# A change to a kernel

A Trainium2 kernel in raw Bass. Each change is traced through the code before it is run; then its result is given, and at the end why.

## The inputs

From the reference program:

~~~python
D_MODEL = 1024
BATCH = 1
SEQ = 512
DEPTH = 1
HEAD_DIM = 64
D_MIX = D_MODEL
N_FOX = (3 * D_MIX // 8) // HEAD_DIM
N_MOBA = (3 * D_MIX // 8) // HEAD_DIM
D_FOX = N_FOX * HEAD_DIM
D_MOBA = N_MOBA * HEAD_DIM
D_LRU = D_MIX - D_FOX - D_MOBA
LRU_GROUP = HEAD_DIM
N_LRU_GROUPS = D_LRU // LRU_GROUP
N_OUT_HEADS = D_MIX // HEAD_DIM
Q_BLOCK = 128
MOBA_BLOCK = 256
MOBA_TOPK = 3
MOBA_Q_CHUNK = 64
CONV_WIDTH = 4
LRU_C = 8.0
D_FF = -(-8 * D_MODEL // (3 * 256)) * 256
ALPHA = (2 * DEPTH) ** 0.25
BETA = (8 * DEPTH) ** -0.25
LN_EPS = 1e-5
RMS_EPS = 1e-6
NEG = -1e30
IN_SIZES = [D_FOX, D_FOX, D_FOX, N_FOX,
            D_MOBA, D_MOBA, D_MOBA,
            D_LRU, D_LRU]
N_IN = sum(IN_SIZES)
IN_SPLITS = [int(s) for s in np.cumsum(IN_SIZES)[:-1]]
kernel_name = "hymba_fox_moba_rglru_deepnorm"
~~~

The reference program's inputs, by name, type and shape:

~~~text
x: float32 [1, 512, 1024]
w_in: float32 [1, 1024, 2822]
b_fgate: float32 [1, 6]
conv_w: float32 [1, 4, 256]
conv_b: float32 [1, 256]
w_rgate: float32 [1, 4, 64, 64]
b_rgate: float32 [1, 256]
w_igate: float32 [1, 4, 64, 64]
b_igate: float32 [1, 256]
lru_lambda: float32 [1, 256]
out_norm_g: float32 [1, 1024]
w_out: float32 [1, 1024, 1024]
ln1_g: float32 [1, 1024]
ln1_b: float32 [1, 1024]
w_ffn_gate: float32 [1, 1024, 2816]
w_ffn_up: float32 [1, 1024, 2816]
w_ffn_down: float32 [1, 2816, 1024]
ln2_g: float32 [1, 1024]
ln2_b: float32 [1, 1024]
~~~

## The kernel

This version passes the check below.

~~~python
import math
from contextlib import ExitStack
import concourse.bass as bass
from concourse import mybir
def hymba_layer(nc, x, w_in, b_fgate, conv_w, conv_b, w_rgate, b_rgate, w_igate, b_igate, lru_lambda,
                out_norm_g, w_out, ln1_g, ln1_b, w_ffn_gate, w_ffn_up, w_ffn_down, ln2_g, ln2_b, out):
    F32 = mybir.dt.float32
    F32R = mybir.dt.float32r
    ALU = mybir.AluOpType
    ACT = mybir.ActivationFunctionType
    P = 128
    _, S, D = x.shape
    DC = D // P
    ST = S // P
    NFOX = b_fgate.shape[1]
    DH = w_rgate.shape[2]
    DLRU = conv_b.shape[1]
    DFOX = NFOX * DH
    DMOBA = D - DLRU - DFOX
    F = w_ffn_gate.shape[2]
    FT = F // P
    CW = conv_w.shape[1]
    H2 = S
    PAIRS = (DFOX + DMOBA) // P
    FOXP = DFOX // P
    MOBAP = DMOBA // P
    LT = DLRU // P
    YT = D // P
    ALPHA = 2 ** 0.25
    SCALE = 1.0 / math.sqrt(DH)
    BIG = 1e30
    LRU_C = 8.0
    LN_EPS = 1e-5
    RMS_EPS = 1e-6
    BN = 512
    C_FQ, C_FK, C_FV, C_FF = 0, DFOX, 2 * DFOX, 3 * DFOX
    C_MQ = C_FF + NFOX
    C_MK = C_MQ + DMOBA
    C_MV = C_MK + DMOBA
    C_LX = C_MV + DMOBA
    C_LG = C_LX + DLRU
    U_FF = 2 * LT
    U_QKV = U_FF + 1
    U_OUT = U_QKV + 3 * PAIRS
    U_FFN = U_OUT + YT
    U_DOWN = U_FFN + 2 * FT
    SLOTS = 4
    proj_col = [C_LX + P * t for t in range(LT)] + [C_LG + P * t for t in range(LT)] + [C_FF]
    for p in range(MOBAP):
        proj_col += [C_MQ + P * p, C_MK + P * p, C_MV + P * p]
    for p in range(FOXP):
        proj_col += [C_FQ + P * p, C_FK + P * p, C_FV + P * p]
    y_tile = [FOXP + MOBAP + t for t in range(LT)]
    y_tile += [FOXP + p for p in range(MOBAP)] + [p for p in range(FOXP)]
    NORMS = YT
    out_tiles = list(y_tile)
    assert max(-(-S // 256), 3) == 3
    ctx = ExitStack()
    common = ctx.enter_context(ExitStack())
    def sb(stack, name, shape, dt=F32):
        return stack.enter_context(nc.sbuf_tensor(name, shape, dt))
    def sem(name):
        return ctx.enter_context(nc.semaphore(name))
    raw = sb(common, "raw", [P, SLOTS, D])
    w_hi = sb(common, "w_hi", [P, SLOTS, D], F32R)
    w_lo = sb(common, "w_lo", [P, SLOTS, D], F32R)
    a_hi = sb(common, "a_hi", [P, DC, S], F32R)
    a_lo = sb(common, "a_lo", [P, DC, S], F32R)
    x_nat = sb(common, "x_nat", [P, ST, D])
    gb = sb(common, "gb", [P, 2, D])
    ident = sb(common, "ident", [P, P])
    stats = sb(common, "stats", [P, 2, D // BN, 6])
    mv = sb(common, "mv", [P, 2, 2])
    eps = sb(common, "eps", [P, 2])
    rstd_ln = sb(common, "rstd_ln", [P, 2])
    mix = ExitStack()
    q_hi = sb(mix, "q_hi", [P, 2, S], F32R)
    q_lo = sb(mix, "q_lo", [P, 2, S], F32R)
    k_hi = sb(mix, "k_hi", [P, 2, S], F32R)
    k_lo = sb(mix, "k_lo", [P, 2, S], F32R)
    vT = sb(mix, "vT", [P, S])
    vv = sb(mix, "vv", [P, ST, 2, 2 * DH], F32R)
    yraw = sb(mix, "yraw", [P, 2, S])
    otmp = sb(mix, "otmp", [DH, S])
    sq = sb(mix, "sq", [P, S])
    rstd = sb(mix, "rstd", [P, S])
    yn = sb(mix, "yn", [P, YT, S])
    mask = sb(mix, "mask", [P, S])
    blockmean = sb(mix, "blockmean", [P, P])
    gate_w = sb(mix, "gate_w", [P, 2 * LT, P])
    par_rows = sb(mix, "par_rows", [P, P])
    par = sb(mix, "par", [P, 32])
    lam = sb(mix, "lam", [P, 8, LT])
    fox_q = sb(mix, "fox_q", [P, 2, S], F32R)
    fox_g = sb(mix, "fox_g", [P, S], F32R)
    fox_k = sb(mix, "fox_k", [P, S], F32R)
    onehot = sb(mix, "onehot", [P, NFOX])
    bf = sb(mix, "bf", [NFOX, 1])
    nmax = sb(mix, "nmax", [P, 2])
    rsum = sb(mix, "rsum", [P, 2])
    rinv = sb(mix, "rinv", [P, 2])
    lru = ExitStack()
    xb = sb(lru, "xb", [P, LT, CW - 1 + S])
    ri = sb(lru, "ri", [P, 2, LT, S])
    xc = sb(lru, "xc", [P, LT, S])
    a_t = sb(lru, "a_t", [P, LT, S])
    th = sb(lru, "th", [P, LT, S])
    lg = sb(lru, "lg", [P, LT, S])
    lru.close()
    att = ExitStack()
    PT_STRIDE = S - P
    PT_COLS = (ST - 1) * PT_STRIDE + S
    pt_hi = sb(att, "pt_hi", [P, 2, PT_COLS], F32R)
    pt_lo = sb(att, "pt_lo", [P, 2, PT_COLS], F32R)
    smask = sb(att, "smask", [P, 2, S])
    prob = sb(att, "prob", [P, 2, S])
    att.close()
    mix.close()
    ffn = ExitStack()
    hid = sb(ffn, "hid", [P, FT * S])
    h_hi = sb(ffn, "h_hi", [P, SLOTS, S], F32R)
    h_lo = sb(ffn, "h_lo", [P, SLOTS, S], F32R)
    silu = sb(ffn, "silu", [P, 2, S])
    z = sb(ffn, "z", [P, 2, D])
    ffn.close()
    fg = yn[0:NFOX, 2:YT, :]
    psum = ctx.enter_context(nc.psum_tensor("psum", [P, 8, H2], F32))
    B_SCORE, B_TRANS, B_OUT = 2, 4, 6
    x_in = [sem(f"x_in{g}") for g in range(ST)]
    raw_in = [sem(f"raw_in{i}") for i in range(SLOTS)]
    par_in = sem("par_in")
    gate_in = sem("gate_in")
    gb_in = sem("gb_in")
    pad_made = sem("pad_made")
    ident_made = sem("ident_made")
    consts_made = sem("consts_made")
    pool_step = sem("pool_step")
    x_tr = sem("x_tr")
    x_hi_done = sem("x_hi_done")
    x_lo_done = sem("x_lo_done")
    w_hi_done = sem("w_hi_done")
    w_lo_done = sem("w_lo_done")
    unit_used = sem("unit_used")
    par_tr = sem("par_tr")
    par_done = sem("par_done")
    xb_done = sem("xb_done")
    conv_done = sem("conv_done")
    gates_mm = sem("gates_mm")
    gates_done = sem("gates_done")
    gelu_done = sem("gelu_done")
    decay_done = sem("decay_done")
    logexp_done = sem("logexp_done")
    log_decay_done = sem("log_decay_done")
    ff_read = sem("ff_read")
    fox_ready = sem("fox_ready")
    fox_q_done = sem("fox_q_done")
    lru_done = sem("lru_done")
    sq_done = sem("sq_done")
    ms_mm = sem("ms_mm")
    ms_read = sem("ms_read")
    yn_done = sem("yn_done")
    q_hi_done = sem("q_hi_done")
    k_hi_done = sem("k_hi_done")
    q_lo_done = sem("q_lo_done")
    k_lo_done = sem("k_lo_done")
    vT_done = sem("vT_done")
    v_tr = sem("v_tr")
    v_hi_done = sem("v_hi_done")
    v_lo_done = sem("v_lo_done")
    scores = sem("scores")
    masked = sem("masked")
    exps = sem("exps")
    probs = sem("probs")
    p_tr = sem("p_tr")
    pt_hi_done = sem("pt_hi_done")
    pt_lo_done = sem("pt_lo_done")
    pv_done = sem("pv_done")
    o_copied = sem("o_copied")
    half_added = sem("half_added")
    y_hi_done = sem("y_hi_done")
    y_lo_done = sem("y_lo_done")
    rows_mixed = sem("rows_mixed")
    sum_done = sem("sum_done")
    x1_done = sem("x1_done")
    x1_tr = sem("x1_tr")
    x1_hi_done = sem("x1_hi_done")
    x1_lo_done = sem("x1_lo_done")
    silu_done = sem("silu_done")
    hid_done = sem("hid_done")
    h_hi_done = sem("h_hi_done")
    h_lo_done = sem("h_lo_done")
    root_arg = sem("root_arg")
    root_done = sem("root_done")
    rstd_done = sem("rstd_done")
    var_done = sem("var_done")
    var_log = sem("var_log")
    rstd_ln_done = sem("rstd_ln_done")
    out_ready = sem("out_ready")
    out_stored = [sem("out_stored0"), sem("out_stored1")]
    rows_down = sem("rows_down")
    dve_step = sem("dve_step")
    w_in_v = w_in[0].rearrange("(c p) n -> p c n", p=P)
    gate_v = w_ffn_gate[0].rearrange("(c p) n -> p c n", p=P)
    up_v = w_ffn_up[0].rearrange("(c p) n -> p c n", p=P)
    x_v = x[0].rearrange("(t p) d -> p t d", p=P)
    out_v = out[0].rearrange("(t p) d -> p t d", p=P)
    def f32(ap):
        return ap.bitcast(F32)
    def unit(u):
        return u % SLOTS
    def score_no(p, i, h):
        return (p * ST + i) * 2 + h + 1
    def by_key(buf, h, i):
        row = buf[:, h, i * P:(i + 1) * P]
        return bass.AP(row.tensor, row.offset, [row.ap[0], [PT_STRIDE, i + 1], [1, P]])
    def blocks(bank, n):
        return psum[:, bank, 0:n * P].rearrange("p (j c) -> p j c", c=P)
    def heads(part):
        return vv[:, :, :, part * DH:(part + 1) * DH]
    def v_blocks():
        return psum[:, B_TRANS, :].rearrange("p (t h c) -> p t h c", t=ST, h=2)
    def wait_y(eng, n):
        if n < LT:
            eng.wait_ge(lru_done, n + 1)
        else:
            eng.wait_ge(half_added, 2 * (n - LT) + 2)
    R_CONV, R_CONVB, R_BR = 0, CW * LT, (CW + 1) * LT
    R_BI, R_LAM, R_G = R_BR + LT, R_BR + 2 * LT, R_BR + 3 * LT
    NPAR = R_G + YT
    PAR_DMAS = 7
    DOWN_TURNS = (FT - 6) // 4
    ATANH = [1.0 / (2 * n + 1) for n in range(1, 9)]
    block = ctx.enter_context(nc.Block())
    @block.sync
    def _(sp):
        def load(u, dst, src):
            if u >= SLOTS:
                sp.wait_ge(w_lo_done, u - SLOTS + 1)
            sp.dma_start(dst, src).then_inc(raw_in[unit(u)], 16)
        def by_chunk(u):
            return raw[:, unit(u), :].rearrange("p (c n) -> p c n", c=DC)
        W = D // ST
        for g in range(ST):
            sp.dma_start(x_nat[:, :, g * W:(g + 1) * W], x_v[:, :, g * W:(g + 1) * W]).then_inc(x_in[g], 16)
            if g == 0:
                load(0, by_chunk(0), w_in_v[:, :, proj_col[0]:proj_col[0] + P])
        for u in range(1, U_OUT):
            load(u, by_chunk(u), w_in_v[:, :, proj_col[u]:proj_col[u] + P])
        for n, m in enumerate(out_tiles):
            load(U_OUT + n, raw[:, unit(U_OUT + n), :], w_out[0, m * P:(m + 1) * P, :])
        with sp.Fori(0, FT // 2) as it:
            for k in range(4):
                u = U_FFN + k
                sp.wait_ge(w_lo_done, it * 4 + (u - SLOTS + 1))
                sp.dma_start(by_chunk(u), (gate_v, up_v)[k % 2][:, :, bass.ds(it * (2 * P) + (k // 2) * P, P)])\
                  .then_inc(raw_in[unit(u)], 16)
        for i, v in enumerate((ln2_g, ln2_b)):
            sp.wait_ge(x1_done, ST)
            sp.dma_start(gb[:, i, :], v[0].partition_broadcast(P)).then_inc(gb_in, 16)
        for f in range(FT):
            load(U_DOWN + f, raw[:, unit(U_DOWN + f), :], w_ffn_down[0, f * P:(f + 1) * P, :])
        for s in range(ST):
            sp.wait_ge(out_ready, s + 1)
            sp.dma_start(out_v[:, s, :], z[:, s % 2, :]).then_inc(out_stored[s % 2], 16)
        for b in range(2):
            sp.wait_ge(out_stored[b], 16 * (ST // 2))
    @block.gpsimd
    def _(pool):
        steps = [0]
        def settle(ins):
            steps[0] += 1
            ins.then_inc(pool_step, 1)
            pool.wait_ge(pool_step, steps[0])
        settle(nc.gpsimd.memset(ident[:, :], 0.0))
        nc.gpsimd.affine_select(out=ident[:, :], in_=ident[:, :], compare_op=ALU.not_equal, fill=1.0, base=0,
                                pattern=[[-1, P]], channel_multiplier=1).then_inc(ident_made, 1)
        settle(nc.gpsimd.memset(gate_w[:, :, :], 0.0))
        for g, w in enumerate((w_rgate, w_igate)):
            for t in range(LT):
                for b in range(2):
                    pool.dma_start(gate_w[b * DH:(b + 1) * DH, g * LT + t, b * DH:(b + 1) * DH],
                                   w[0, 2 * t + b, :, :]).then_inc(gate_in, 16)
        nc.gpsimd.memset(xb[:, :, 0:CW - 1], 0.0).then_inc(pad_made, 1)
        settle(nc.gpsimd.memset(eps[:, 0:1], RMS_EPS))
        settle(nc.gpsimd.memset(eps[:, 1:2], LN_EPS))
        settle(nc.gpsimd.memset(blockmean[:, :], 0.0))
        for b in range(2):
            settle(nc.gpsimd.memset(blockmean[b * DH:(b + 1) * DH, b * DH:(b + 1) * DH], 1.0 / DH))
        settle(nc.gpsimd.memset(mask[:, :], 0.0))
        settle(nc.gpsimd.affine_select(out=mask[:, S - P:S], in_=mask[:, S - P:S], compare_op=ALU.is_ge, fill=BIG,
                                       base=0, pattern=[[-1, P]], channel_multiplier=1))
        settle(nc.gpsimd.memset(onehot[:, :], 0.0))
        for b in range(4):
            settle(nc.gpsimd.affine_select(out=onehot[:, :], in_=onehot[:, :], compare_op=ALU.not_equal, fill=1.0,
                                           base=-32 * b, pattern=[[-1, NFOX]], channel_multiplier=1))
        settle(nc.gpsimd.memset(f32(fox_g[:, :]), 0.0))
        settle(nc.gpsimd.memset(f32(fox_k[:, :]), 0.0))
        for b, (buf, v) in enumerate(((fox_g, 1.0), (fox_g, 1.0), (fox_k, -1.0), (fox_k, -1.0))):
            ins = nc.gpsimd.memset(f32(buf[32 * b:32 * b + NFOX, :]), v)
            if b < 3:
                settle(ins)
        ins.then_inc(consts_made, 1)
        pool.wait_ge(fox_ready, 4)
        for p in range(MOBAP, PAIRS):
            pool.wait_ge(scores, score_no(p - 1, ST - 1, 1))
            for h in range(2):
                head = 2 * (p - MOBAP) + h
                nc.gpsimd.tensor_scalar(fox_q[:, h, :], f32(fox_g[:, :]), onehot[:, head:head + 1], None, ALU.mult)\
                  .then_inc(fox_q_done, 1)
    @block.scalar
    def _(act):
        for src, r, n in ((conv_w[0].rearrange("j (t p) -> (j t) p", p=P), R_CONV, CW * LT),
                          (conv_b[0].rearrange("(t p) -> t p", p=P), R_CONVB, LT),
                          (b_rgate[0].rearrange("(t p) -> t p", p=P), R_BR, LT),
                          (b_igate[0].rearrange("(t p) -> t p", p=P), R_BI, LT),
                          (lru_lambda[0].rearrange("(t p) -> t p", p=P), R_LAM, LT),
                          (out_norm_g[0].rearrange("(t p) -> t p", p=P), R_G, YT)):
            act.dma_start(par_rows[r:r + n, :], src).then_inc(par_in, 16)
        act.dma_start(bf[:, :], b_fgate[0].rearrange("(h a) -> h a", a=1)).then_inc(par_in, 16)
        def split_w(u, turn=0):
            act.wait_ge(raw_in[unit(u)], turn * 16 + 16 * (u // SLOTS + 1))
            if u >= SLOTS:
                act.wait_ge(unit_used, turn * 4 + (u - SLOTS + 1))
            nc.scalar.activation(w_hi[:, unit(u), :], raw[:, unit(u), :], ACT.Copy).then_inc(w_hi_done, 1)
        for c in range(DC):
            if c == 4:
                split_w(0)
            act.wait_ge(x_tr, c + 1)
            nc.scalar.activation(a_hi[:, c, :], psum[:, 2 + c % 6, :], ACT.Copy).then_inc(x_hi_done, 1)
        split_w(1)
        for i, v in enumerate((ln1_g, ln1_b)):
            act.dma_start(gb[:, i, :], v[0].partition_broadcast(P)).then_inc(gb_in, 16)
        for t in range(LT):
            split_w(t + 2)
            act.wait_ge(unit_used, t + 1)
            nc.scalar.activation(xb[:, t, CW - 1:], psum[:, t % 2, :], ACT.Copy).then_inc(xb_done, 1)
        for t in range(LT):
            split_w(LT + t + 2)
            act.wait_ge(unit_used, LT + t + 1)
            nc.scalar.activation(lg[:, t, :], psum[:, (LT + t) % 2, :], ACT.Gelu_apprx_tanh).then_inc(gelu_done, 1)
        act.wait_ge(gates_mm, 1)
        act.wait_ge(par_done, 1)
        for g in range(2):
            for t in range(LT):
                b = (R_BR, R_BI)[g] + t
                nc.scalar.activation(ri[:, g, t, :], psum[:, 2 + g * LT + t, :], ACT.Sigmoid,
                                     bias=par[:, b:b + 1]).then_inc(gates_done, 1)
        split_w(U_FF + 2)
        nc.scalar.activation(lam[:, 0, :], par[:, R_LAM:R_LAM + LT], ACT.Abs).then_inc(logexp_done, 1)
        act.wait_ge(logexp_done, 1)
        nc.scalar.activation(lam[:, 1, :], lam[:, 0, :], ACT.Exp, scale=-1.0).then_inc(logexp_done, 1)
        act.wait_ge(unit_used, U_FF + 1)
        act.wait_ge(par_in, 16 * PAR_DMAS)
        nc.scalar.activation(fg[:, 0, :], psum[0:NFOX, U_FF % 2, :], ACT.Abs, bias=bf[:, 0:1]).then_inc(logexp_done, 1)
        act.wait_ge(logexp_done, 3)
        nc.scalar.activation(fg[:, 1, :], fg[:, 0, :], ACT.Exp, scale=-1.0).then_inc(logexp_done, 1)
        split_w(U_QKV + 2)
        act.wait_ge(log_decay_done, 2)
        act.wait_ge(gates_done, LT)
        for t in range(LT):
            nc.scalar.activation(a_t[:, t, :], ri[:, 0, t, :], ACT.Exp, scale=lam[:, 6, t:t + 1]).then_inc(decay_done, 1)
            nc.scalar.activation(th[:, t, :], ri[:, 0, t, :], ACT.Tanh, scale=lam[:, 7, t:t + 1]).then_inc(decay_done, 1)
        act.wait_ge(root_arg, 1)
        nc.scalar.activation(th[:, :, :], th[:, :, :], ACT.Sqrt).then_inc(root_done, 1)
        nc.scalar.preload_act_table_set("natural_log_exp_and_others")
        def q_high(p, u):
            act.wait_ge(unit_used, u + 1)
            nc.scalar.activation(q_hi[:, p % 2, :], psum[:, u % 2, :], ACT.Copy, scale=-SCALE).then_inc(q_hi_done, 1)
        def k_high(p, u):
            act.wait_ge(unit_used, u + 1)
            nc.scalar.activation(k_hi[:, p % 2, :], psum[:, u % 2, :], ACT.Copy).then_inc(k_hi_done, 1)
        def v_copy(p, u):
            act.wait_ge(unit_used, u + 1)
            if p >= 1:
                act.wait_ge(v_tr, p)
            nc.scalar.activation(vT[:, :], psum[:, u % 2, :], ACT.Copy).then_inc(vT_done, 1)
        def square(n):
            wait_y(act, n)
            if n >= 1:
                act.wait_ge(ms_mm, n)
            nc.scalar.activation(sq[:, :], yraw[:, n % 2, :], ACT.Square).then_inc(sq_done, 1)
        def rms(n):
            act.wait_ge(ms_mm, n + 1)
            if n >= 1:
                act.wait_ge(yn_done, n)
            nc.scalar.activation(rstd[:, :], psum[:, B_OUT, :], ACT.Ln, bias=eps[:, 0:1]).then_inc(ms_read, 1)
            act.wait_ge(ms_read, n + 1)
            nc.scalar.activation(rstd[:, :], rstd[:, :], ACT.Exp, scale=-0.5).then_inc(rstd_done, 1)
        def rstd_rows(n, s):
            k = n * ST + s
            act.wait_ge(var_done, k + 1)
            r = rstd_ln[:, s % 2:s % 2 + 1]
            nc.scalar.activation(r, mv[:, s % 2, 1:2], ACT.Ln, bias=eps[:, 1:2]).then_inc(var_log, 1)
            act.wait_ge(var_log, k + 1)
            nc.scalar.activation(r, r, ACT.Exp, scale=-0.5).then_inc(rstd_ln_done, 1)
        def y_high(n):
            act.wait_ge(yn_done, n + 1)
            act.wait_ge(unit_used, U_OUT)
            nc.scalar.activation(a_hi[:, n, :], yn[:, n, :], ACT.Copy).then_inc(y_hi_done, 1)
        def exponentials(p, i):
            for h in range(2):
                n = score_no(p, i, h)
                act.wait_ge(masked, n)
                if n > 2:
                    act.wait_ge(p_tr, n - 2)
                nc.scalar.activation(prob[:, h, 0:(i + 1) * P], smask[:, h, 0:(i + 1) * P], ACT.Exp, scale=-1.0,
                                     bias=nmax[:, h:h + 1], accum_out=rsum[:, h:h + 1]).then_inc(exps, 1)
        def transposed_hi(p, i):
            for h in range(2):
                act.wait_ge(p_tr, score_no(p, i, h))
                if i == 0 and p >= 1:
                    act.wait_ge(pv_done, 2 * (p - 1) + h + 1)
                nc.scalar.activation(by_key(pt_hi, h, i), blocks(B_TRANS + h, i + 1), ACT.Copy).then_inc(pt_hi_done, 1)
        def attend(p, u):
            more = p + 1 < PAIRS
            if not more:
                y_high(0)
            act.wait_ge(v_tr, p + 1)
            if p >= 1:
                act.wait_ge(pv_done, 2 * p)
            nc.scalar.activation(heads(0), v_blocks(), ACT.Copy).then_inc(v_hi_done, 1)
            exponentials(p, 0)
            square(p + 1)
            split_w(u + 2)
            exponentials(p, 1)
            transposed_hi(p, 0)
            if not more:
                y_high(1)
                y_high(2)
            exponentials(p, 2)
            transposed_hi(p, 1)
            rms(p + 1)
            if more:
                q_high(p + 1, u)
            split_w(u + 3)
            exponentials(p, 3)
            transposed_hi(p, 2)
            if more:
                k_high(p + 1, u + 1)
                split_w(u + 4)
            else:
                y_high(3)
            transposed_hi(p, 3)
            if more:
                v_copy(p + 1, u + 2)
            for h in range(2):
                act.wait_ge(pv_done, 2 * p + h + 1)
                if 2 * p + h >= 1:
                    act.wait_ge(half_added, 2 * p + h)
                nc.scalar.activation(otmp[:, :], psum[DH:P, B_OUT + h, :], ACT.Copy).then_inc(o_copied, 1)
        act.wait_ge(consts_made, 1)
        q_high(0, U_QKV)
        split_w(U_QKV + 3)
        square(0)
        k_high(0, U_QKV + 1)
        rms(0)
        split_w(U_QKV + 4)
        v_copy(0, U_QKV + 2)
        for p in range(PAIRS):
            attend(p, U_QKV + 3 * (p + 1))
        for n in range(LT + 2, NORMS - 1):
            y_high(n)
        square(NORMS - 1)
        rms(NORMS - 1)
        y_high(NORMS - 1)
        for n in range(SLOTS, YT):
            split_w(U_OUT + n)
        def x1_high(s):
            act.wait_ge(x1_tr, s + 1)
            nc.scalar.activation(a_hi[:, :, s * P:(s + 1) * P],
                                 psum[:, 2 * s:2 * s + 2, :].rearrange("p b (c n) -> p (b c) n", n=P),
                                 ACT.Copy).then_inc(x1_hi_done, 1)
        rstd_rows(0, 0)
        for s in range(1, ST - 1):
            rstd_rows(0, s)
            x1_high(s - 1)
        split_w(U_FFN)
        split_w(U_FFN + 1)
        rstd_rows(0, ST - 1)
        x1_high(ST - 2)
        x1_high(ST - 1)
        def ffn_turn(it):
            for f in range(2):
                for k in range(2):
                    split_w(U_FFN + 2 + 2 * f + k, it)
                act.wait_ge(unit_used, it * 4 + (U_FFN + 2 * f + 1))
                if it is not first:
                    act.wait_ge(hid_done, it * 2 + (f - 1))
                nc.scalar.activation(silu[:, f, :], psum[:, 2 * f, :], ACT.Silu).then_inc(silu_done, 1)
        first = 0
        ffn_turn(first)
        with act.Fori(1, FT // 2) as it:
            ffn_turn(it)
        def split_h(f, turn=0):
            if f >= SLOTS:
                act.wait_ge(unit_used, turn * 4 + (U_DOWN + f - SLOTS + 1))
            act.wait_ge(hid_done, turn * 4 + (f + 1))
            nc.scalar.activation(h_hi[:, f % SLOTS, :], hid[:, bass.ds(turn * (4 * S) + f * S, S)], ACT.Copy)\
              .then_inc(h_hi_done, 1)
        split_h(0)
        split_h(1)
        for f in range(2, 4):
            split_w(U_DOWN + f)
            split_h(f)
        with act.Fori(0, DOWN_TURNS) as it:
            for f in range(4, 8):
                split_w(U_DOWN + f, it)
                split_h(f, it)
        for f in range(FT - 2, FT):
            split_w(U_DOWN + f)
            split_h(f)
        nc.scalar.preload_act_table_set("natural_log_exp_and_others")
        for s in range(ST):
            rstd_rows(1, s)
    @block.vector
    def _(dve):
        steps = [0]
        def step(ins):
            steps[0] += 1
            ins.then_inc(dve_step, 1)
        def settled():
            dve.wait_ge(dve_step, steps[0])
        def split_w(u, turn=0):
            dve.wait_ge(w_hi_done, turn * 4 + (u + 1))
            nc.vector.tensor_tensor(w_lo[:, unit(u), :], raw[:, unit(u), :], f32(w_hi[:, unit(u), :]), ALU.subtract)\
              .then_inc(w_lo_done, 1)
        def log_sigmoid(t):
            step(nc.vector.tensor_scalar(t(3), t(1), 2.0, None, ALU.add))
            settled()
            step(nc.vector.reciprocal(t(4), t(3)))
            settled()
            step(nc.vector.tensor_tensor(t(3), t(1), t(4), ALU.mult))
            settled()
            step(nc.vector.tensor_tensor(t(4), t(3), t(3), ALU.mult))
            settled()
            step(nc.vector.tensor_scalar(t(5), t(4), ATANH[-1], None, ALU.mult))
            for c in reversed(ATANH[:-1]):
                settled()
                step(nc.vector.scalar_tensor_tensor(t(5), t(5), c, t(4), ALU.add, ALU.mult))
            settled()
            step(nc.vector.scalar_tensor_tensor(t(5), t(5), 1.0, t(3), ALU.add, ALU.mult))
            settled()
            step(nc.vector.scalar_tensor_tensor(t(0), t(5), -2.0, t(2), ALU.mult, ALU.add))
            settled()
        dve.wait_ge(par_tr, 1)
        nc.vector.tensor_copy(par[:, 0:NPAR], psum[:, 1, 0:NPAR]).then_inc(par_done, 1)
        for c in range(DC):
            if c == 4:
                split_w(0)
            dve.wait_ge(x_hi_done, c + 1)
            nc.vector.tensor_tensor(a_lo[:, c, :], psum[:, 2 + c % 6, :], f32(a_hi[:, c, :]), ALU.subtract)\
              .then_inc(x_lo_done, 1)
        split_w(1)
        dve.wait_ge(par_done, 1)
        for t in range(LT):
            split_w(t + 2)
            dve.wait_ge(xb_done, t + 1)
            dve.wait_ge(pad_made, 1)
            def tap(j):
                n = R_CONV + j * LT + t
                return xb[:, t, j:j + S], par[:, n:n + 1]
            src, w = tap(CW - 1)
            step(nc.vector.tensor_scalar(xc[:, t, :], src, w, par[:, R_CONVB + t:R_CONVB + t + 1], ALU.mult, ALU.add))
            for j in reversed(range(CW - 1)):
                src, w = tap(j)
                settled()
                ins = nc.vector.scalar_tensor_tensor(xc[:, t, :], src, w, xc[:, t, :], ALU.mult, ALU.add)
                if j:
                    step(ins)
            ins.then_inc(conv_done, 1)
        split_w(LT + 2)
        split_w(LT + 3)
        split_w(LT + 4)
        dve.wait_ge(logexp_done, 2)
        step(nc.vector.tensor_scalar(lam[:, 2, :], par[:, R_LAM:R_LAM + LT], 0.0, None, ALU.min))
        log_sigmoid(lambda k: lam[:, k, :])
        for k, sign in ((6, 1.0), (7, -1.0)):
            nc.vector.tensor_scalar(lam[:, k, :], lam[:, 0, :], sign * LRU_C, None, ALU.mult).then_inc(log_decay_done, 1)
        dve.wait_ge(logexp_done, 4)
        nc.vector.tensor_scalar(fg[:, 2, :], psum[0:NFOX, U_FF % 2, :], bf[:, 0:1], 0.0, ALU.add, ALU.min)\
          .then_inc(ff_read, 1)
        split_w(U_QKV + 2)
        dve.wait_ge(decay_done, 2 * LT)
        dve.wait_ge(gates_done, 2 * LT)
        sq_a = xb[:, :, 0:S]
        step(nc.vector.tensor_tensor(sq_a, a_t[:, :, :], a_t[:, :, :], ALU.mult))
        settled()
        step(nc.vector.scalar_tensor_tensor(th[:, :, :], sq_a, 1.0, th[:, :, :], ALU.add, ALU.mult))
        settled()
        nc.vector.tensor_scalar(th[:, :, :], th[:, :, :], 1e-32, None, ALU.max).then_inc(root_arg, 1)
        step(nc.vector.tensor_tensor(xc[:, :, :], ri[:, 1, :, :], xc[:, :, :], ALU.mult))
        settled()
        dve.wait_ge(root_done, 1)
        step(nc.vector.tensor_tensor(th[:, :, :], th[:, :, :], xc[:, :, :], ALU.mult))
        settled()
        for t in range(LT):
            step(nc.vector.tensor_tensor_scan(xb[:, t, 0:S], a_t[:, t, :], th[:, t, :], 0.0, ALU.mult, ALU.add))
        dve.wait_ge(gelu_done, LT)
        settled()
        for t in range(LT):
            nc.vector.tensor_tensor(yraw[:, t, :], xb[:, t, 0:S], lg[:, t, :], ALU.mult).then_inc(lru_done, 1)
        def forget_bias():
            dve.wait_ge(ff_read, 1)
            log_sigmoid(lambda k: fg[:, k, :])
            dve.wait_ge(consts_made, 1)
            step(nc.vector.tensor_tensor_scan(fg[:, 1, :], f32(fox_g[0:NFOX, :]), fg[:, 0, :], 0.0, ALU.mult, ALU.add))
            settled()
            nc.vector.tensor_copy(fox_k[0:NFOX, :], fg[:, 1, :]).then_inc(fox_ready, 1)
            nc.vector.tensor_copy(fox_g[64:64 + NFOX, :], fg[:, 1, :]).then_inc(fox_ready, 1)
            dve.wait_ge(fox_ready, 2)
            f_hi = f32(fox_k[0:NFOX, :])
            nc.vector.tensor_tensor(fox_k[32:32 + NFOX, :], fg[:, 1, :], f_hi, ALU.subtract).then_inc(fox_ready, 1)
            nc.vector.tensor_tensor(fox_g[96:96 + NFOX, :], fg[:, 1, :], f_hi, ALU.subtract).then_inc(fox_ready, 1)
        def q_low(p, u):
            dve.wait_ge(q_hi_done, p + 1)
            nc.vector.scalar_tensor_tensor(q_lo[:, p % 2, :], psum[:, u % 2, :], -SCALE, f32(q_hi[:, p % 2, :]),
                                           ALU.mult, ALU.subtract).then_inc(q_lo_done, 1)
        def k_low(p, u):
            dve.wait_ge(k_hi_done, p + 1)
            nc.vector.tensor_tensor(k_lo[:, p % 2, :], psum[:, u % 2, :], f32(k_hi[:, p % 2, :]), ALU.subtract)\
              .then_inc(k_lo_done, 1)
        def norm(n):
            dve.wait_ge(rstd_done, n + 1)
            g = R_G + y_tile[n]
            nc.vector.scalar_tensor_tensor(yn[:, n, :], yraw[:, n % 2, :], par[:, g:g + 1], rstd[:, :],
                                           ALU.mult, ALU.mult).then_inc(yn_done, 1)
        def y_low(n):
            dve.wait_ge(y_hi_done, n + 1)
            nc.vector.tensor_tensor(a_lo[:, n, :], yn[:, n, :], f32(a_hi[:, n, :]), ALU.subtract).then_inc(y_lo_done, 1)
        def mask_scores(p, i):
            w = (i + 1) * P
            for h in range(2):
                n = score_no(p, i, h)
                dve.wait_ge(scores, n)
                if n > 2:
                    dve.wait_ge(exps, n - 2)
                nc.vector.tensor_tensor_reduce(out=smask[:, h, 0:w], in0=psum[:, B_SCORE + h, 0:w], in1=mask[:, S - w:S],
                                               scale=1.0, scalar=BIG, op0=ALU.add, op1=ALU.min,
                                               accum_out=nmax[:, h:h + 1]).then_inc(masked, 1)
        def normalise(p, i):
            for h in range(2):
                dve.wait_ge(exps, score_no(p, i, h))
                step(nc.vector.reciprocal(rinv[:, h:h + 1], rsum[:, h:h + 1]))
            for h in range(2):
                settled()
                row = prob[:, h, 0:(i + 1) * P]
                nc.vector.tensor_scalar(row, row, rinv[:, h:h + 1], None, ALU.mult).then_inc(probs, 1)
        def transposed_lo(p, i):
            for h in range(2):
                dve.wait_ge(pt_hi_done, score_no(p, i, h))
                nc.vector.tensor_tensor(by_key(pt_lo, h, i), blocks(B_TRANS + h, i + 1), f32(by_key(pt_hi, h, i)),
                                        ALU.subtract).then_inc(pt_lo_done, 1)
        def attend(p, u):
            more = p + 1 < PAIRS
            if not more:
                y_low(0)
            dve.wait_ge(v_hi_done, p + 1)
            nc.vector.tensor_tensor(heads(1), v_blocks(), f32(heads(0)), ALU.subtract).then_inc(v_lo_done, 1)
            mask_scores(p, 0)
            split_w(u + 2)
            normalise(p, 0)
            mask_scores(p, 1)
            transposed_lo(p, 0)
            normalise(p, 1)
            mask_scores(p, 2)
            if not more:
                y_low(1)
                y_low(2)
            transposed_lo(p, 1)
            if more:
                q_low(p + 1, u)
            split_w(u + 3)
            normalise(p, 2)
            norm(p + 1)
            mask_scores(p, 3)
            transposed_lo(p, 2)
            normalise(p, 3)
            if more:
                k_low(p + 1, u + 1)
                split_w(u + 4)
            else:
                y_low(3)
            transposed_lo(p, 3)
            for h in range(2):
                dve.wait_ge(o_copied, 2 * p + h + 1)
                nc.vector.tensor_tensor(yraw[h * DH:(h + 1) * DH, (p + LT) % 2, :], psum[0:DH, B_OUT + h, :],
                                        otmp[:, :], ALU.add).then_inc(half_added, 1)
        forget_bias()
        q_low(0, U_QKV)
        split_w(U_QKV + 3)
        norm(0)
        k_low(0, U_QKV + 1)
        split_w(U_QKV + 4)
        for p in range(PAIRS):
            attend(p, U_QKV + 3 * (p + 1))
        for n in range(LT + 2, NORMS - 1):
            y_low(n)
        norm(NORMS - 1)
        y_low(NORMS - 1)
        for n in range(SLOTS, YT):
            split_w(U_OUT + n)
        def layer_norm(n, s, dst, done):
            zs, m = z[:, s % 2, :], mv[:, s % 2, :]
            step(nc.vector.scalar_tensor_tensor(zs.rearrange("p (b n) -> p b n", b=2), x_nat[:, s, :].rearrange("p (b n) -> p b n", b=2),
                                                ALPHA, psum[:, 2 * s:2 * s + 2, :], ALU.mult, ALU.add))
            settled()
            for b in range(D // BN):
                step(nc.vector.bn_stats(stats[:, s % 2, b, :], zs[:, b * BN:(b + 1) * BN]))
            settled()
            nc.vector.bn_aggr(m, stats[:, s % 2, :, :].rearrange("p b k -> p (b k)")).then_inc(var_done, 1)
            dve.wait_ge(rstd_ln_done, n * ST + s + 1)
            r = rstd_ln[:, s % 2:s % 2 + 1]
            step(nc.vector.tensor_scalar(zs, zs, m[:, 0:1], r, ALU.subtract, ALU.mult))
            settled()
            step(nc.vector.tensor_tensor(zs, zs, gb[:, 0, :], ALU.mult))
            settled()
            nc.vector.tensor_tensor(dst, zs, gb[:, 1, :], ALU.add).then_inc(done, 1)
        def x1_low(s):
            dve.wait_ge(x1_hi_done, s + 1)
            cols = a_hi[:, :, s * P:(s + 1) * P]
            nc.vector.tensor_tensor(a_lo[:, :, s * P:(s + 1) * P],
                                    psum[:, 2 * s:2 * s + 2, :].rearrange("p b (c n) -> p (b c) n", n=P),
                                    f32(cols), ALU.subtract).then_inc(x1_lo_done, 1)
        dve.wait_ge(gb_in, 32)
        for s in range(ST):
            if s < ST - 1:
                dve.wait_ge(rows_mixed, s + 1)
            else:
                dve.wait_ge(unit_used, U_FFN)
            layer_norm(0, s, x_nat[:, s, :], x1_done)
            if s >= 1:
                x1_low(s - 1)
            if s == ST - 2:
                split_w(U_FFN)
                split_w(U_FFN + 1)
        x1_low(ST - 1)
        def ffn_turn(it):
            for f in range(2):
                for k in range(2):
                    split_w(U_FFN + 2 + 2 * f + k, it)
                dve.wait_ge(silu_done, it * 2 + (f + 1))
                dve.wait_ge(unit_used, it * 4 + (U_FFN + 2 * f + 2))
                nc.vector.tensor_tensor(hid[:, bass.ds(it * (2 * S) + f * S, S)], psum[:, 2 * f + 1, :], silu[:, f, :],
                                        ALU.mult).then_inc(hid_done, 1)
        ffn_turn(0)
        with dve.Fori(1, FT // 2) as it:
            ffn_turn(it)
        def split_h(f, turn=0):
            dve.wait_ge(h_hi_done, turn * 4 + (f + 1))
            nc.vector.tensor_tensor(h_lo[:, f % SLOTS, :], hid[:, bass.ds(turn * (4 * S) + f * S, S)],
                                    f32(h_hi[:, f % SLOTS, :]), ALU.subtract).then_inc(h_lo_done, 1)
        split_h(0)
        split_h(1)
        for f in range(2, 4):
            split_w(U_DOWN + f)
            split_h(f)
        with dve.Fori(0, DOWN_TURNS) as it:
            for f in range(4, 8):
                split_w(U_DOWN + f, it)
                split_h(f, it)
        for f in range(FT - 2, FT):
            split_w(U_DOWN + f)
            split_h(f)
        dve.wait_ge(gb_in, 64)
        for s in range(ST):
            dve.wait_ge(rows_down, s + 1)
            if s >= 2:
                dve.wait_ge(out_stored[s % 2], 16 * (s // 2))
            layer_norm(1, s, z[:, s % 2, :], out_ready)
    @block.tensor
    def _(pe):
        def three(dst, s_hi, s_lo, m_hi, m_lo, start, stop):
            nc.tensor.matmul(dst, s_hi, m_hi, start=start, stop=False)
            nc.tensor.matmul(dst, s_hi, m_lo, start=False, stop=False)
            return nc.tensor.matmul(dst, s_lo, m_hi, start=False, stop=stop)
        def unit_ready(u, turn=0):
            pe.wait_ge(w_lo_done, turn * 4 + (u + 1))
        def chunk(dst, u, c):
            cols = slice(c * P, (c + 1) * P)
            return three(dst, w_hi[:, unit(u), cols], w_lo[:, unit(u), cols], a_hi[:, c, :], a_lo[:, c, :],
                         c == 0, c == DC - 1)
        def bank_free(u):
            v = u - 2
            if v < 0:
                if u == 1:
                    pe.wait_ge(par_done, 1)
            elif v < LT:
                pe.wait_ge(xb_done, v + 1)
            elif v < 2 * LT:
                pe.wait_ge(gelu_done, v - LT + 1)
            elif v == U_FF:
                pe.wait_ge(ff_read, 1)
            else:
                p, k = divmod(v - U_QKV, 3)
                pe.wait_ge((q_lo_done, k_lo_done, vT_done)[k], p + 1)
        def project(u, quarter):
            if quarter == 0:
                unit_ready(u)
                bank_free(u)
            for c in range(2 * quarter, 2 * quarter + 2):
                if u == 0:
                    pe.wait_ge(x_lo_done, c + 1)
                last = chunk(psum[:, u % 2, :], u, c)
            if quarter == 3:
                last.then_inc(unit_used, 1)
        def gates():
            pe.wait_ge(conv_done, LT)
            pe.wait_ge(gate_in, 16 * 4 * LT)
            for g in range(2):
                for t in range(LT):
                    last = nc.tensor.matmul(psum[:, 2 + g * LT + t, :], gate_w[:, g * LT + t, :], xc[:, t, :],
                                            start=True, stop=True)
            last.then_inc(gates_mm, 1)
        def mean_square(n):
            pe.wait_ge(sq_done, n + 1)
            if n >= 1:
                pe.wait_ge(ms_read, n)
            nc.tensor.matmul(psum[:, B_OUT, :], blockmean[:, :], sq[:, :], start=True, stop=True).then_inc(ms_mm, 1)
        def transpose_v(p):
            pe.wait_ge(vT_done, p + 1)
            if p >= 1:
                pe.wait_ge(pt_lo_done, score_no(p - 1, ST - 1, 0))
            for t in range(ST):
                last = nc.tensor.transpose(psum[:, B_TRANS, t * P:(t + 1) * P], vT[:, t * P:(t + 1) * P], ident[:, :])
            last.then_inc(v_tr, 1)
        def score(p, i):
            w = (i + 1) * P
            if i == 0:
                pe.wait_ge(q_lo_done, p + 1)
                pe.wait_ge(k_lo_done, p + 1)
            for h in range(2):
                n = score_no(p, i, h)
                if n > 2:
                    pe.wait_ge(masked, n - 2)
                dst = psum[:, B_SCORE + h, 0:w]
                rows = slice(h * DH, (h + 1) * DH)
                cols = slice(i * P, (i + 1) * P)
                fox = p >= MOBAP
                if fox:
                    pe.wait_ge(fox_q_done, 2 * (p - MOBAP) + h + 1)
                    nc.tensor.matmul(dst, fox_q[:, h, cols], fox_k[:, 0:w], start=True, stop=False)
                b = p % 2
                three(dst, q_hi[rows, b, cols], q_lo[rows, b, cols], k_hi[rows, b, 0:w], k_lo[rows, b, 0:w],
                      not fox, True).then_inc(scores, 1)
        def transpose_p(p, i):
            for h in range(2):
                n = score_no(p, i, h)
                pe.wait_ge(probs, n)
                if n > 2:
                    pe.wait_ge(pt_lo_done, n - 2)
                if i == 0 and h == 0:
                    pe.wait_ge(v_lo_done, p + 1)
                for j in range(i + 1):
                    last = nc.tensor.transpose(psum[:, B_TRANS + h, j * P:(j + 1) * P], prob[:, h, j * P:(j + 1) * P],
                                               ident[:, :])
                last.then_inc(p_tr, 1)
        def values(p, h):
            pe.wait_ge(pt_lo_done, score_no(p, ST - 1, h))
            pe.wait_ge(ms_read, p + 2)
            if p >= 1:
                pe.wait_ge(half_added, 2 * (p - 1) + h + 1)
            for j in range(ST):
                cols = slice(j * PT_STRIDE + j * P, j * PT_STRIDE + S)
                for buf in (pt_hi, pt_lo):
                    last = nc.tensor.matmul(psum[:, B_OUT + h, j * P:S], vv[:, j, h, :], buf[:, h, cols],
                                            start=(j == 0 and buf is pt_hi), stop=(j == ST - 1 and buf is pt_lo))
            last.then_inc(pv_done, 1)
        def rows_times(s, a_parts, w_slot, first, last_one, only=None):
            hi, lo = (a[:, s * P:(s + 1) * P] for a in a_parts)
            steps = [(hi, w_hi, 0), (hi, w_hi, 1), (hi, w_lo, 0), (hi, w_lo, 1), (lo, w_hi, 0), (lo, w_hi, 1)]
            for k in (only if only is not None else range(6)):
                a, w, half = steps[k]
                last = nc.tensor.matmul(psum[:, 2 * s + half, :], a, w[:, w_slot, half * S:(half + 1) * S],
                                        start=first and k < 2, stop=last_one and k >= 4)
            return last
        def mix_rows(s, n, only=None):
            if s == 0 or n >= SLOTS:
                unit_ready(U_OUT + n)
                pe.wait_ge(y_lo_done, n + 1)
            return rows_times(s, (a_hi[:, n, :], a_lo[:, n, :]), unit(U_OUT + n), n == 0, n == YT - 1, only)
        def attend(p, beside):
            take = iter(beside)
            def piece(n=1):
                for _ in range(n):
                    next(take)()
            piece()
            transpose_v(p)
            score(p, 0)
            piece()
            score(p, 1)
            piece()
            transpose_p(p, 0)
            score(p, 2)
            mean_square(p + 1)
            piece()
            transpose_p(p, 1)
            piece()
            score(p, 3)
            piece()
            transpose_p(p, 2)
            piece(2)
            transpose_p(p, 3)
            piece(2)
            values(p, 0)
            piece()
            values(p, 1)
            piece()
        pe.wait_ge(ident_made, 1)
        pe.wait_ge(par_in, 16 * PAR_DMAS)
        nc.tensor.transpose(psum[:, 1, 0:NPAR], par_rows[0:NPAR, :], ident[0:NPAR, 0:NPAR]).then_inc(par_tr, 1)
        for c in range(DC):
            pe.wait_ge(x_in[c * ST // DC], 16)
            if c >= 6:
                pe.wait_ge(x_lo_done, c - 5)
            for t in range(ST):
                last = nc.tensor.transpose(psum[:, 2 + c % 6, t * P:(t + 1) * P], x_nat[:, t, c * P:(c + 1) * P],
                                           ident[:, :])
            last.then_inc(x_tr, 1)
        for u in range(U_FF):
            for quarter in range(4):
                project(u, quarter)
            if u == U_FF - 2:
                gates()
        for u in range(U_FF, U_QKV + 3):
            for quarter in range(4):
                project(u, quarter)
            if u == U_QKV + 1:
                mean_square(0)
        pe.wait_ge(gates_done, 2 * LT)
        for p in range(PAIRS):
            u = U_QKV + 3 * (p + 1)
            if p + 1 < PAIRS:
                beside = [(lambda v=u + k // 4, q=k % 4: project(v, q)) for k in range(12)]
            else:
                beside = [(lambda n=k // 3, t=k % 3: mix_rows(0, n, (2 * t, 2 * t + 1))) for k in range(12)]
            attend(p, beside)
        pe.wait_ge(masked, score_no(PAIRS - 1, ST - 1, 1))
        for n in range(SLOTS):
            mix_rows(1, n)
        mean_square(NORMS - 1)
        pe.wait_ge(pt_lo_done, score_no(PAIRS - 1, ST - 1, 1))
        for n in range(SLOTS):
            mix_rows(2, n)
        pe.wait_ge(ms_read, NORMS)
        for n in range(SLOTS):
            mix_rows(3, n).then_inc(unit_used, 1)
        def transpose_x1(s):
            pe.wait_ge(x1_done, s + 1)
            for c in range(DC):
                last = nc.tensor.transpose(psum[:, 2 * s + c // 4, (c % 4) * P:(c % 4 + 1) * P],
                                           x_nat[:, s, c * P:(c + 1) * P], ident[:, :])
            last.then_inc(x1_tr, 1)
        for s in range(ST):
            for n in range(SLOTS, YT):
                last = mix_rows(s, n)
                if s == ST - 1:
                    last.then_inc(unit_used, 1)
            if s < ST - 1:
                last.then_inc(rows_mixed, 1)
            if s >= 1:
                transpose_x1(s - 1)
        transpose_x1(ST - 1)
        pe.wait_ge(x1_lo_done, ST)
        def ffn_turn(it):
            for k in range(4):
                unit_ready(U_FFN + k, it)
                if it is not first:
                    pe.wait_ge((silu_done, hid_done)[k % 2], it * 2 + (k // 2 - 1))
                for c in range(DC):
                    last = chunk(psum[:, k, :], U_FFN + k, c)
                last.then_inc(unit_used, 1)
        first = 0
        ffn_turn(first)
        with pe.Fori(1, FT // 2) as it:
            ffn_turn(it)
        pe.wait_ge(silu_done, FT)
        pe.wait_ge(hid_done, FT)
        def down(f, s, turn=0):
            return rows_times(s, (h_hi[:, f % SLOTS, :], h_lo[:, f % SLOTS, :]), unit(U_DOWN + f),
                              f == 0, f == FT - 1)
        def down_ready(f, turn=0):
            unit_ready(U_DOWN + f, turn)
            pe.wait_ge(h_lo_done, turn * 4 + (f + 1))
        for f in range(2):
            down_ready(f)
            for s in range(ST):
                last = down(f, s)
            last.then_inc(unit_used, 1)
        with pe.Fori(0, DOWN_TURNS) as it:
            for f in range(2, 6):
                down_ready(f, it)
                for s in range(ST):
                    last = down(f, s)
                last.then_inc(unit_used, 1)
        for s in range(ST):
            for f in range(FT - 4, FT):
                if s == 0:
                    down_ready(f)
                last = down(f, s)
            last.then_inc(rows_down, 1)
    ctx.close()
_INS = ['x', 'w_in', 'b_fgate', 'conv_w', 'conv_b', 'w_rgate', 'b_rgate', 'w_igate', 'b_igate', 'lru_lambda',
        'out_norm_g', 'w_out', 'ln1_g', 'ln1_b', 'w_ffn_gate', 'w_ffn_up', 'w_ffn_down', 'ln2_g', 'ln2_b']
def kernel(**inputs):
    import numpy as np
    import concourse.bacc as bacc
    from concourse.bass_utils import run_bass_kernel_spmd
    nc = bacc.Bacc("TRN2", target_bir_lowering=False, num_devices=1)
    arrays, args = {}, []
    for name in _INS:
        a = np.ascontiguousarray(inputs[name])
        arrays[f"in_{name}_dram"] = a
        args.append(nc.dram_tensor(f"in_{name}_dram", a.shape, mybir.dt.from_np(a.dtype), kind="ExternalInput").ap())
    shape = np.shape(inputs['x'])
    args.append(nc.dram_tensor("out_0_dram", shape, mybir.dt.float32, kind="ExternalOutput").ap())
    hymba_layer(nc, *args)
    r = run_bass_kernel_spmd(nc, [arrays], core_ids=[0])
    return r.results[0]["out_0_dram"]
~~~

## The check

Each version is built for the chip and then run in the instruction-level simulator with its race detector on. The run must end, and the outputs must be finite and agree with the reference within bounds. A version can fail by a data race, a semaphore race, a deadlock, NaN or inf, wrong values, a read of memory that it has not written, or a refusal by the build. The simulator fills memory that was never written with NaN and refuses most reads of bytes that still belong to an earlier tile.

## Change 1, to the kernel above

~~~diff
--- before.py
+++ after.py
@@ -113,7 +113,7 @@
     pt_hi = sb(att, "pt_hi", [P, 2, PT_COLS], F32R)
     pt_lo = sb(att, "pt_lo", [P, 2, PT_COLS], F32R)
     smask = sb(att, "smask", [P, 2, S])
-    prob = sb(att, "prob", [P, 2, S])
+    prob = sb(att, "prob", [P, 2, 2, S])
     att.close()
     mix.close()
     ffn = ExitStack()
@@ -401,9 +401,9 @@
             for h in range(2):
                 n = score_no(p, i, h)
                 act.wait_ge(masked, n)
-                if n > 2:
-                    act.wait_ge(p_tr, n - 2)
-                nc.scalar.activation(prob[:, h, 0:(i + 1) * P], smask[:, h, 0:(i + 1) * P], ACT.Exp, scale=-1.0,
+                if n > 4:
+                    act.wait_ge(p_tr, n - 4)
+                nc.scalar.activation(prob[:, i % 2, h, 0:(i + 1) * P], smask[:, h, 0:(i + 1) * P], ACT.Exp, scale=-1.0,
                                      bias=nmax[:, h:h + 1], accum_out=rsum[:, h:h + 1]).then_inc(exps, 1)
         def transposed_hi(p, i):
             for h in range(2):
@@ -420,18 +420,18 @@
                 act.wait_ge(pv_done, 2 * p)
             nc.scalar.activation(heads(0), v_blocks(), ACT.Copy).then_inc(v_hi_done, 1)
             exponentials(p, 0)
-            square(p + 1)
             split_w(u + 2)
             exponentials(p, 1)
             transposed_hi(p, 0)
-            if not more:
+            square(p + 1)
+            if more:
+                q_high(p + 1, u)
+            else:
                 y_high(1)
                 y_high(2)
             exponentials(p, 2)
             transposed_hi(p, 1)
             rms(p + 1)
-            if more:
-                q_high(p + 1, u)
             split_w(u + 3)
             exponentials(p, 3)
             transposed_hi(p, 2)
@@ -643,7 +643,7 @@
                 step(nc.vector.reciprocal(rinv[:, h:h + 1], rsum[:, h:h + 1]))
             for h in range(2):
                 settled()
-                row = prob[:, h, 0:(i + 1) * P]
+                row = prob[:, i % 2, h, 0:(i + 1) * P]
                 nc.vector.tensor_scalar(row, row, rinv[:, h:h + 1], None, ALU.mult).then_inc(probs, 1)
         def transposed_lo(p, i):
             for h in range(2):
@@ -654,27 +654,27 @@
             more = p + 1 < PAIRS
             if not more:
                 y_low(0)
+            mask_scores(p, 0)
             dve.wait_ge(v_hi_done, p + 1)
             nc.vector.tensor_tensor(heads(1), v_blocks(), f32(heads(0)), ALU.subtract).then_inc(v_lo_done, 1)
-            mask_scores(p, 0)
-            split_w(u + 2)
             normalise(p, 0)
             mask_scores(p, 1)
+            split_w(u + 2)
+            normalise(p, 1)
             transposed_lo(p, 0)
-            normalise(p, 1)
             mask_scores(p, 2)
-            if not more:
+            if more:
+                q_low(p + 1, u)
+            else:
                 y_low(1)
                 y_low(2)
             transposed_lo(p, 1)
-            if more:
-                q_low(p + 1, u)
+            normalise(p, 2)
+            mask_scores(p, 3)
+            norm(p + 1)
             split_w(u + 3)
-            normalise(p, 2)
-            norm(p + 1)
-            mask_scores(p, 3)
+            normalise(p, 3)
             transposed_lo(p, 2)
-            normalise(p, 3)
             if more:
                 k_low(p + 1, u + 1)
                 split_w(u + 4)
@@ -851,8 +851,8 @@
                 if i == 0 and h == 0:
                     pe.wait_ge(v_lo_done, p + 1)
                 for j in range(i + 1):
-                    last = nc.tensor.transpose(psum[:, B_TRANS + h, j * P:(j + 1) * P], prob[:, h, j * P:(j + 1) * P],
-                                               ident[:, :])
+                    last = nc.tensor.transpose(psum[:, B_TRANS + h, j * P:(j + 1) * P],
+                                               prob[:, i % 2, h, j * P:(j + 1) * P], ident[:, :])
                 last.then_inc(p_tr, 1)
         def values(p, h):
             pe.wait_ge(pt_lo_done, score_no(p, ST - 1, h))
@@ -890,17 +890,17 @@
             score(p, 1)
             piece()
             transpose_p(p, 0)
+            piece()
             score(p, 2)
+            piece()
+            transpose_p(p, 1)
             mean_square(p + 1)
             piece()
-            transpose_p(p, 1)
+            score(p, 3)
+            transpose_p(p, 2)
+            piece(3)
+            transpose_p(p, 3)
             piece()
-            score(p, 3)
-            piece()
-            transpose_p(p, 2)
-            piece(2)
-            transpose_p(p, 3)
-            piece(2)
             values(p, 0)
             piece()
             values(p, 1)
~~~

### Trace

1. The diff in order.
 - `prob` becomes `[P, 2, 2, S]` in the `att` stack.
 - `exponentials`: the `p_tr` wait goes from n-2 to n-4, and the write goes to `prob[:, i % 2, h]`.
 - ACT `attend`: `square(p + 1)` moves after `transposed_hi(p, 0)`; `q_high` moves before `exponentials(p, 2)`.
 - `normalise` and `transpose_p` use `i % 2`.
 - DVE `attend`: `mask_scores(p, 0)` goes ahead of the `v_lo` subtract; `split_w`, `normalise`, `q_low`, `norm` and `transposed_lo` are reordered. `y_low(1)` and `y_low(2)` still follow `mask_scores(p, 2)`.
 - PE `attend`: a `piece()` now stands between `transpose_p(p, 0)` and `score(p, 2)`, and later pieces, `mean_square` and `score(p, 3)` move.

2. Space, in bytes per partition.
 - `common`: raw, w_hi and w_lo 49152; a_hi and a_lo 32768; x_nat 16384; gb 8192; ident 512; small ones 128. Sum 107136.
 - `mix`: q/k 16384; vT 2048; vv 4096; yraw 4096; otmp, sq and rstd 6144; yn 16384; mask 2048; blockmean 512; gate_w 2048; par_rows 512; par 128; lam 64; fox_q 4096; fox_g and fox_k 4096; onehot, bf and the three statistics 52. Sum 62708, running total 169844.
 - `att`: PT_COLS = 3·384 + 512 = 1664, so pt_hi and pt_lo take 26624; smask 4096; prob 8192. Sum 38912, total 208756.
 The Trainium skill's SBUF page gives about 208 KiB usable. About 4,000 bytes remain, enough for small padding. It fits.
 The `lru` overlay takes 28696 bytes from 169844, while `prob` starts 30720 above that base, so they do not overlap. The `ffn` overlay ends at 107136 + 73728 = 180864, also below `prob`.

3. Is the wait on n-4 right for `prob`? Numbers n = (p·4 + i)·2 + h + 1; the same h and the same i % 2 recur after two rows, which is 4 numbers. ST = 4 is even, so the parity continues over p. For n = 5 the wait is `p_tr` ≥ 1, the transpose of n = 1, which read `prob[:, 0, 0]`. The PE read and the DVE in-place scaling before it are both finished. Closed.

4. Is `rsum[:, h]` overwritten before the reciprocal reads it, now that n-2 is gone? `exponentials` still waits `masked` n. On DVE, `mask_scores(p, i+1)` stands after `normalise(p, i)` for every i, and that function passes `settled()` after both reciprocals. For n = 3, masked 3 follows the reciprocal of n = 1. Closed by `settled()`.

5. Can the new `reciprocal` overwrite `rinv` while the last `tensor_scalar` reads it? For n = 1 the scaling precedes `mask_scores(p, 1)` in DVE's strict FIFO queue. That mask increments `masked` to 3, ACT's exponential 3 waits for it, and the reciprocal waits `exps` 3. The old read is thus behind a semaphore chain that starts later on its own queue. The passing kernel leans on the same kind of chain for bank reads: `v_copy` is followed by `y_high(0)`, whose `y_hi_done` leads to `y_lo_done` 1 before PE writes bank 0 or 1. No race found.

6. Ordinary pairs, p = 0 to 4, with `more` true. Pieces are project quarters: k0 before `transpose_v`, k1 after `score(p, 0)`, k2 after `score(p, 1)`, k3 after `transpose_p(p, 0)`. After k3, unit u is used and `unit_used` reaches u + 1. `q_high(p + 1, u)` waits exactly that; `exponentials(p, 1)` and `transposed_hi(p, 0)` precede it and need only earlier PE work. `q_low` then gives `q_lo_done` p + 2, which `project(u + 2, 0)` needs before `transpose_p(p, 3)`. `mean_square(p + 1)` needs `sq_done` from a square ahead of `exponentials(p, 2)`. k_high's unit u + 1 ends with k7, within `piece(3)`. The pieces count 1+1+1+1+1+1+3+1+1+1 = 12. No cycle here.

7. Last pair, p = 5. `beside` is `mix_rows(0, n, (2 * t, 2 * t + 1))` with n = k // 3 and t = k % 3. So k0, k1, k2 are n = 0 and k3 is n = 1, t = 0. Inside, `if s == 0 or n >= SLOTS` holds because s = 0, giving `pe.wait_ge(y_lo_done, n + 1)`. For k0 to k2 this needs 1, supplied by `y_low(0)` at the head of DVE's `attend`. For k3 it needs 2.

8. Where does k3 stand? PE now runs `piece()`, `transpose_v`, `score(p, 0)`, `piece()`, `score(p, 1)`, `piece()`, `transpose_p(p, 0)`, `piece()`, `score(p, 2)`. The fourth piece, k3, is ahead of `score(5, 2)`. Before the change it was after that score.

9. Who brings `y_lo_done` to 2? Only `y_low`. DVE runs `mask_scores(p, 2)` and after it, in the `else`, `y_low(1)`. `mask_scores(5, 2)` begins with `dve.wait_ge(scores, n)`, n = (5·4 + 2)·2 + 0 + 1 = 45. `scores` reaches 45 only by the first head of `score(5, 2)`, since `score(5, 1)` ends at 44.
 PE holds at k3 for `y_lo_done` ≥ 2; DVE holds at `scores` ≥ 45 in front of the instruction that would give 2. Each waits behind the other in an in-order queue. ACT's `y_high(1)` does run, since it follows `transposed_hi(5, 0)`, whose `p_tr` is already given, but this only releases `y_hi_done`. It cannot move DVE past its wait.

10. Remaining places, briefly. DVE's early `mask_scores(p, 0)` needs `score(p, 0)`, which does not wait for `v_lo_done`; only `transpose_p(p, 0)` does, after it. B_TRANS reuse still waits `pt_lo_done` n-2, and the four `transposed_lo` calls remain in ascending order. New access patterns stay two-dimensional, on tensors of the same types.

11. Weighing: space, `prob`, `rsum`, `rinv` and the ordinary pairs all close. The cycle of steps 7 to 9 depends on no timing and is met in the last attention pair of every run. The forecast is a hang: PE at `y_lo_done` ≥ 2 against DVE at `scores` ≥ 45.

Verdict before the run: it deadlocks (chance of passing: 2 in 100).

### Result

The version deadlocked.

~~~text
DeadlockException: Deadlock detected!
simulate(): machine quiescent with 9 timeline(s) still parked — deadlock:
  Core 0: DVE waits for PE, PE waits for DVE.
  The program has branches, so an instruction said to be still to come may never run.
  Core 0: DVE is stuck at I-1709 (EventSemaphore, just before kernel.py:637): scores (Sem147) is 44 and must be >= 45. PE I-3308 (Matmult, kernel.py:775) would add 1, but comes 6 instructions after I-3301, where PE is stuck; 3 more instructions would add to it.
  Core 0: PE is stuck at I-3301 (Matmult, kernel.py:873): y_lo_done (Sem158) is 1 and must be >= 2. DVE I-1715 (TensorTensor, kernel.py:629) would add 1, but comes 6 instructions after I-1709, where DVE is stuck; 6 more instructions would add to it.
  Core 0: ACT is stuck at I-779 (EventSemaphore, just before kernel.py:406): masked (Sem148) is 44 and must be >= 45. DVE I-4260 (ISA, kernel.py:637) would add 1, but comes 2 instructions after I-1709, where DVE is stuck; 3 more instructions would add to it.
  Core 0: SP is stuck at I-113 (DMACopy, kernel.py:239): w_lo_done (Sem119) is 26 and must be >= 27. DVE I-1739 (TensorTensor, kernel.py:525) would add 1, but comes 21 instructions after I-1709, where DVE is stuck; 22 more instructions would add to it.
  Core 0: PL is stuck at I-4183 (EventSemaphore, just after kernel.py:308): barrier_Pool_Activation_PE_DVE_SP_gather (Sem96) is 0 and must be >= 4. SP I-4180 (Drain, just after kernel.py:264) would add 1, but comes 45 instructions a
~~~

## Trying a fix

Steps 7 to 9 found this: PE is stuck with `y_lo_done` 1 of 2 and DVE with `scores` 44 of 45. The new `piece()` ahead of `score(p, 2)` set it off. The repair issues `score(p, 2)` before the fourth piece; exchanging those two lines leaves the other queues as changed.

~~~diff
--- before.py
+++ after.py
@@ -891,6 +891,6 @@
             piece()
             transpose_p(p, 0)
+            score(p, 2)
             piece()
-            score(p, 2)
             piece()
             transpose_p(p, 1)
~~~

With `score(5, 2)` issued first, DVE passes `mask_scores(5, 2)` and reaches `y_low(1)`. Pieces still count 12, and the fourth still precedes `transpose_p(p, 1)`, so `q_high` gets `unit_used`. The later pieces need `y_lo_done` 3 before `transpose_p(5, 3)` and 4 before `values(5, 0)`; `y_low(2)` and `y_low(3)` depend only on rows already issued. A race over `rinv`, or one after the last pair, is the remaining risk, and it looks small. Chance of passing: 88 in 100.

The patched version passed the check.

The pass confirms that issuing `score(p, 2)` before the fourth piece lets the run end without a reported race; the patched version was not run on a chip. The patch cures the cycle. It gives up the filler between `transpose_p(p, 0)` and `score(p, 2)`, in the ordinary pairs too. Issuing `y_low(1)` ahead of `mask_scores(p, 2)` would likely keep that filler.

## Why change 1 failed

The deciding rule comes from the code and the message: a wait must not stand ahead, in its own stream, of what its producer needs. Before the change, `score(5, 2)` was issued ahead of the fourth piece, and that order alone protected these lines. No timing can satisfy the two waits. The Trainium skill's page on debugging hangs lists an unsatisfiable set of semaphore waits as a hang cause, so a chip would hang too.

The trace in hindsight. The forecast was right. Steps 7 to 9 decided it, and they hold. The recounts agree: 208756 bytes with about 4,000 left, 12 pieces per pair, and `prob` reused after 4 score numbers. The patched version keeps the doubled `prob`, the n-4 wait and the reordered `normalise` calls, so its pass supports the closings of steps 2 to 5 in the simulator; it does not settle them for a chip. Step 6 was traced with the fourth piece ahead of `score(p, 2)`; the patched version exchanges the two, so its pass supports that step's other waits and its count. The trace named no second fault, and the run showed none.

To carry over. When filler work is moved ahead of a producing step on one engine, check the filler's waits for every kind of filler, above all the last trip's different one. For each such wait, confirm that the other engine's increment does not stand, directly or through a further engine, behind a wait for the step just overtaken.
